# A change to a kernel

A Trainium2 kernel in raw Bass. Each change is traced through the code before it is run; then its result is given, and at the end why.

## The inputs

From the reference program:

~~~python
D_MODEL = 1024
BATCH = 1
SEQ = 512
DEPTH = 1
DEC_BATCH = 8
DEC_SEQ = 1
PAST_LEN = 4096
PAGE_SIZE = 128
MIX_WIDTH = D_MODEL
LRU_WIDTH = MIX_WIDTH // 2
LRU_HEADS = 8
LRU_HEAD_DIM = LRU_WIDTH // LRU_HEADS
CONV_WIDTH = 4
LRU_C = 8.0
MLA_WIDTH = MIX_WIDTH - LRU_WIDTH
MLA_HEADS = 8
QK_NOPE_DIM = 64
QK_ROPE_DIM = 32
QK_HEAD_DIM = QK_NOPE_DIM + QK_ROPE_DIM
V_HEAD_DIM = MLA_WIDTH // MLA_HEADS
Q_LORA_RANK = 256
KV_LORA_RANK = 128
ROPE_THETA = 10000.0
ATTN_SCALE = QK_HEAD_DIM ** -0.5
D_FF = 2816
FFN_CONV_WIDTH = 3
Q_BLOCK = 128
EPS = 1e-6
IN_COLS = 2 * LRU_WIDTH + Q_LORA_RANK + KV_LORA_RANK + QK_ROPE_DIM
IN_SPLITS = (LRU_WIDTH, 2 * LRU_WIDTH, 2 * LRU_WIDTH + Q_LORA_RANK,
             2 * LRU_WIDTH + Q_LORA_RANK + KV_LORA_RANK)
kernel_name = 'hymba_rglru_mla_convffn_adaln_step'
~~~

The reference program's inputs, by name, type and shape:

~~~text
x_prompt: float32 [1, 512, 1024]
x_sample: float32 [8, 1, 1024]
cache_kv_latent: float32 [1, 320, 128, 128]
cache_k_rope: float32 [1, 320, 128, 32]
state_lru_h: float32 [1, 8, 512]
state_lru_conv: float32 [1, 8, 3, 512]
state_ffn_conv: float32 [1, 8, 2, 5632]
page_table: int32 [8, 32]
c_prompt: float32 [1, 1024]
c_sample: float32 [8, 1024]
w_ada: float32 [1, 1024, 6144]
b_ada: float32 [1, 6144]
norm1_g: float32 [1, 1024]
w_in: float32 [1, 1024, 1440]
lru_conv_w: float32 [1, 4, 512]
lru_conv_b: float32 [1, 512]
lru_w_a: float32 [1, 8, 64, 64]
lru_b_a: float32 [1, 512]
lru_w_x: float32 [1, 8, 64, 64]
lru_b_x: float32 [1, 512]
lru_lambda: float32 [1, 512]
q_lora_norm_g: float32 [1, 256]
w_uq: float32 [1, 256, 768]
q_nope_norm_g: float32 [1, 64]
q_rope_norm_g: float32 [1, 32]
kv_lora_norm_g: float32 [1, 128]
k_rope_norm_g: float32 [1, 32]
w_ukv: float32 [1, 128, 1024]
k_nope_norm_g: float32 [1, 64]
lru_out_norm_g: float32 [1, 512]
mla_out_norm_g: float32 [1, 512]
w_o: float32 [1, 1024, 1024]
norm2_g: float32 [1, 1024]
w_up: float32 [1, 1024, 5632]
ffn_conv_w: float32 [1, 3, 5632]
ffn_conv_b: float32 [1, 5632]
w_down: float32 [1, 2816, 1024]
~~~

## The kernel

This version passes the check below. Parts that the changes do not touch are left out, as marked.

~~~python
from contextlib import ExitStack
import concourse.bass as bass
from concourse import mybir
F32 = mybir.dt.float32
I32 = mybir.dt.int32
ALU = mybir.AluOpType
ACT = mybir.ActivationFunctionType
AX = mybir.AxisListType
RMAX = bass.bass_isa.ReduceOp.max
P = 128
D = 1024
KT = D // P
NP, NS = 512, 8
T = NP + NS
H = T // 2
LT = 4
LW = LT * P
HEADS = 8
NOPE, ROPE, VD = 64, 32, 64
QK = NOPE + ROPE
KV = 128
QL = 256
IN = 2 * LW + QL + KV + ROPE
FF = 2816
FT = FF // P
PAGE = 128
PAGES = 32
POOL = 320
KTILES = PAGES + 1
EPS = 1e-6
SCALE = float(QK) ** -0.5
NEG = -1e30
LN2 = 0.6931471805599453
ROWS = {}
# ... lines 35 to 38 left out
    ROWS[_name] = _r
    _r += _n
NROWS = _r
CC = {}
_c = 0
for _name, _n in (("ident", P), ("ones", P), ("blk", P), ("perm", QK), ("mask", P), ("spread", P), ("cos", T),
                  ("sin", T), ("tail", 1)):
    CC[_name] = _c
    _c += _n
NCONST = _c
def constants():
    import numpy as np
    c = np.zeros((P, NCONST), np.float32)
# ... lines 52 to 68 left out
    ang = (pos[None, :] * inv[:, None]).astype(np.float32)
    c[NOPE:NOPE + half, CC["cos"]:CC["cos"] + T] = np.cos(ang)
    c[NOPE + half:QK, CC["cos"]:CC["cos"] + T] = np.cos(ang)
    c[NOPE:NOPE + half, CC["sin"]:CC["sin"] + T] = np.sin(ang)
    c[NOPE + half:QK, CC["sin"]:CC["sin"] + T] = np.sin(ang)
    c[1:, CC["tail"]] = NEG
    return c
class Steps:
    def __init__(self, eng, sem):
        self.eng, self.sem, self.n, self.base = eng, sem, 0, 0
    def did(self, ins):
        ins.then_inc(self.sem, 1)
        self.n += 1
        return self.base + self.n
    def need(self, v):
        self.eng.wait_ge(self.sem, v)
    def seq(self, ins):
        self.need(self.did(ins))
    def enter(self, i, per):
        self.start, self.base, self.n, self.per = self.n, self.n + i * per, 0, per
    def leave(self, laps):
        assert self.n == self.per, (self.n, self.per)
        self.n, self.base = self.start + laps * self.per, 0
J_PAR = 0
J_XT = J_PAR + 4
J_ADA1 = J_XT + KT
J_N1 = J_ADA1 + 8
J_WIN = J_N1 + 1
J_GATE = J_WIN + 12
J_NQ = J_GATE + 8
J_NKV = J_NQ + 1
J_KR = J_NKV + 1
J_NLRU = J_KR + 2
J_LOUT = J_NLRU + 1
J_ADA2 = J_LOUT + 7
J_HEAD = J_ADA2 + 16
POFF = [0, P, 3 * P, 6 * P]
TOFF = [0, 4 * P, 7 * P, 9 * P]
class HeadJobs:
    def __init__(self, e):
        b = J_HEAD + 7 * e
        self.q, self.qms, self.qrot, self.kn, self.kms, self.vw, self.qa = range(b, b + 7)
        self.s = [J_HEAD + 14 + 4 * e + n for n in range(4)]
        self.p = [J_HEAD + 22 + 4 * e + n for n in range(4)]
        self.pv = J_HEAD + 30 + e
HEAD_LAP = 32
J_SPREAD = J_HEAD + HEAD_LAP * (HEADS // 2)
J_DEC = J_SPREAD + 1
NG = 9
UNIT = 36
PV_AT = 5
# ... lines 120 to 132 left out
UJ = unit_jobs()
J_UNIT1 = J_DEC + UNIT - 1
J_PVLAST = J_UNIT1 + UNIT * (NS - 1)
J_VP = J_PVLAST + 1
J_NMLA = J_VP + 1
J_WO = J_NMLA + 1
J_N2 = J_WO + KT
J_FST = J_N2 + 1
J_UP = J_FST + 1
J_DOWN = J_UP + 2 * FT
J_Y = J_DOWN + KT
J_FT = J_Y + 5
def build(nc, t):
    with ExitStack() as ctx:
        def sb(name, shape, dt=F32):
            return ctx.enter_context(nc.sbuf_tensor(name, shape, dt))
        def sem(name):
            return ctx.enter_context(nc.semaphore(name))
        cst = sb("cst", [P, NCONST])
        par_rows = sb("par_rows", [P, 3, P])
        par = sb("par", [P, NROWS])
# ... lines 154 to 158 left out
        modT = sb("modT", [P, 48, 9])
        gmod = sb("gmod", [P, KT, 9])
        cT = sb("cT", [P, KT, 9])
        small = sb("small", [P, 64])
        RW = sb("RW", [P, 12288])
        RB = sb("RB", [P, 13200])
        ring = RW[:, 0:8192].rearrange("p (c k n) -> p c k n", c=4, k=KT)
        RA = RW[:, 8192:12288].rearrange("p (c k n) -> p c k n", c=4, k=KT)
        def sq_flat(a, n):
            return sq[:, :, :].rearrange("p k n -> p (k n)")[:, a:a + n]
        def C(name, w=P, rows=(0, P)):
            return cst[rows[0]:rows[1], CC[name]:CC[name] + w]
        ident, ones = C("ident"), C("ones")
        def pr(name, k=0, n=1, rows=(0, P)):
            return par[rows[0]:rows[1], ROWS[name] + k:ROWS[name] + k + n]
# ... lines 174 to 180 left out
        def take(n):
            nonlocal o
            o += n
            assert o <= 13200, o
            return RB[:, o - n:o]
        XX = take(LT * (3 + T)).rearrange("p (t n) -> p t n", t=LT)
        GG = take(LT * T).rearrange("p (t n) -> p t n", t=LT)
        XC = take(LT * T).rearrange("p (t n) -> p t n", t=LT)
        TA = take(LT * T).rearrange("p (t n) -> p t n", t=LT)
        TI = take(LT * T).rearrange("p (t n) -> p t n", t=LT)
        AA = take(LT * T).rearrange("p (t n) -> p t n", t=LT)
# ... lines 192 to 195 left out
        BD = sb("BD", [P, 2, LT, P])
# ... lines 197 to 209 left out
        QA = sb("QA", [P, NS, HEADS])
        QRS = sb("QRS", [P, NS, HEADS])
        QBD = sb("QBD", [P, NS, 4, HEADS])
        OL = sb("OL", [P, NS, HEADS])
        rden = sb("rden", [P, HEADS])[:, :]
        d8 = sb("d8", [P, KT, NS])
        wkn = sb("wkn", [P, HEADS * NOPE])
        ptab = sb("ptab", [1, NS * PAGES], I32)
        newrow = sb("newrow", [1, NS, KV + ROPE])
        o = 0
        latT = [take(4 * P) for _ in range(2)]
        krTt = [take(P) for _ in range(2)]
        sqd = [take(1024) for _ in range(2)]
        ssd = [take(KTILES * HEADS) for _ in range(2)]
# ... lines 224 to 232 left out
        lat = [RW[:, e * n_lat:(e + 1) * n_lat].rearrange("p (c d) -> p c d", c=KTILES) for e in range(2)]
        kr_ = [RW[:, 2 * n_lat + e * n_kr:2 * n_lat + (e + 1) * n_kr].rearrange("p (c d) -> p c d", c=36) for e in range(2)]
# ... lines 235 to 237 left out
        UW = 2 + T
        UU = [sq_flat(2 * UW * e, 2 * UW).rearrange("p (g n) -> p g n", g=2) for e in range(2)]
        CV = [sq_flat(4 * UW + T * g, T) for g in range(2)]
        GE = sq_flat(4 * UW + 2 * T, T)
        UT = sb("UT", [P, 2 * FT, 10])
        FS = sb("FS", [P, 2 * FT, 2 * NS])
# ... lines 244 to 246 left out
        ps = [ctx.enter_context(nc.psum_tensor(f"ps{i}", [P, 2, 512], F32)) for i in range(4)]
        psum_full = [sem(f"psum_full{i}") for i in range(4)]
        psum_free = [sem(f"psum_free{i}") for i in range(4)]
        def halves(j, rows=(0, P)):
            return ps[j % 4][rows[0]:rows[1], :, 0:H]
        def flat(j):
            return ps[j % 4][:, :, :].rearrange("p a b -> p (a b)")
        def two(ap):
            return ap.rearrange("p (a n) -> p a n", a=2)
        s_cst = sem("consts_in")
        s_par = sem("params_in")
        s_x = sem("x_in")
        s_ada = [sem(f"w_ada_in{i}") for i in range(4)]
        s_hp = sem("h_scaled")
        s_hd = sem("h_decode_done")
        s_tiny = sem("mult_argument_done")
        s_win = [sem(f"w_in_in{i}") for i in range(4)]
        s_bd = sem("gate_weights_in")
        s_bdz = sem("gate_weights_cleared")
        s_parz = sem("param_rows_cleared")
# ... lines 267 to 298 left out
        s_kn = sem("k_head_done")
        s_gq = sem("q_times_k_gain_done")
        s_nm = sem("row_max_done")
        s_p = sem("exp_done")
        s_pn = sem("probs_normed")
        s_pt = sem("page_table_in")
        s_lat = [sem(f"cache_in{e}") for e in range(2)]
        s_new = sem("new_token_rows_in")
        s_newc = sem("new_token_tile_done")
        s_clr = sem("new_token_tiles_cleared")
        s_tT = sem("latents_transposed_copied")
        s_sqd = sem("key_squares_done")
        s_sqr = sem("key_squares_summed")
# ... lines 312 to 327 left out
        s_wv = sem("value_weights_in")
# ... lines 329 to 339 left out
        def full(eng, j, lap=0):
            eng.wait_ge(psum_full[j % 4], j // 4 + 1 + lap)
        def claim(eng, j, lap=0):
            if j // 4 >= 1 or not isinstance(lap, int):
                eng.wait_ge(psum_free[j % 4], j // 4 + lap)
        def free_value(j, lap=0):
            return j // 4 + 1 + lap
        block = ctx.enter_context(nc.Block())
        @block.sync
        def _(sp):
            sp.dma_start(cst[:, :], t["consts"]).then_inc(s_cst, 16)
            x3 = t["x_prompt"].rearrange("b (a p) d -> p (b a) d", p=P)
            sp.dma_start(c_tok[0:1, :], t["c_prompt"]).then_inc(s_x, 16)
            sp.dma_start(c_tok[1:9, :], t["c_sample"]).then_inc(s_x, 16)
            sp.wait_ge(s_parz, 1)
            def rows(name, src, part=0):
                n = src.shape[0]
                sp.dma_start(par_rows[ROWS[name]:ROWS[name] + n, part, 0:src.shape[1]], src).then_inc(s_par, 16)
            for name in ("b_ada", "norm1_g", "lru_conv_b", "lru_b_a", "lru_b_x", "lru_lambda",
                         "q_lora_norm_g", "kv_lora_norm_g", "lru_out_norm_g", "mla_out_norm_g", "norm2_g"):
# ... lines 360 to 375 left out
            for c in range(4):
                sp.dma_start(ring[:, c, :, :], wa[:, :, c, :]).then_inc(s_ada[c], 16)
            for c in range(4):
                full(sp, J_ADA1 + c)
                sp.dma_start(ring[:, c, :, :], wa[:, :, 4 + c, :]).then_inc(s_ada[c], 16)
            wi = t["w_in"].rearrange("l (k p) n -> p (l k) n", p=P)
            for m in range(12):
# ... lines 383 to 393 left out
            for a in range(5):
                sp.wait_ge(psum_free[(J_LOUT + a) % 4], free_value(J_LOUT + a))
            sp.dma_start(t["o_kv_p"].rearrange("l b (a p) d -> p (l b a) d", p=P), otok[:, 0:4, 0:KV]).then_inc(s_out, 16)
            sp.dma_start(t["o_kr_p"].rearrange("l b (a p) d -> p (l b a) d", p=P), otok[:, 0:4, KV:KV + ROPE]).then_inc(s_out, 16)
            sp.dma_start(t["o_kv_s"].rearrange("l b s d -> (l b s) d"), otok[0:NS, 4, 0:KV]).then_inc(s_out, 16)
            sp.dma_start(t["o_kr_s"].rearrange("l b s d -> (l b s) d"), otok[0:NS, 4, KV:KV + ROPE]).then_inc(s_out, 16)
            for a in range(5, 7):
                sp.wait_ge(psum_free[(J_LOUT + a) % 4], free_value(J_LOUT + a))
            sp.dma_start(t["o_lru_h_p"].rearrange("l b w -> (l b) w"), lout[0:1, 0, :]).then_inc(s_out, 16)
            sp.dma_start(t["o_lru_h_s"].rearrange("l b w -> (l b) w"), lout[1:9, 0, :]).then_inc(s_out, 16)
            sp.dma_start(t["o_lru_conv_p"].rearrange("l b r w -> (l b r) w"), lout[0:3, 1, :]).then_inc(s_out, 16)
            sp.dma_start(t["o_lru_conv_s"][0, :, 2, :], lout[3:11, 1, :]).then_inc(s_out, 16)
            for c in range(4):
                sp.dma_start(ring[:, c, :, :], wa[:, :, 8 + c, :]).then_inc(s_ada[c], 16)
            with sp.Fori(1, 4) as i:
                for c in range(4):
                    full(sp, J_ADA2 + c, i - 1)
                    sp.dma_start(ring[:, c, :, :], wa[:, :, bass.ds(8 + c + 4 * i, 1), :]).then_inc(s_ada[c], 16)
            sp.dma_start(ptab[:, :], t["page_table"].rearrange("b (o n) -> o (b n)", o=1)).then_inc(s_pt, 16)
            sp.dma_start(newrow[0:1, :, :], otok[0:NS, 4, :]).then_inc(s_new, 16)
            wq = t["w_uq"].rearrange("l (k p) (h n) -> p (l k) h n", p=P, h=HEADS)
            wk = t["w_ukv"].rearrange("l p (h n) -> p (l h) n", h=HEADS)
            def head_weights(e, h):
                sp.dma_start(wuq[:, e, :, :], wq[:, :, h, :]).then_inc(s_hw[e], 16)
                sp.dma_start(wukv[:, e, :], wk[:, h, :]).then_inc(s_hw[e], 16)
            sp.dma_start(wkn[:, :].rearrange("p (h n) -> p h n", h=HEADS),
                         t["w_ukv"][0].rearrange("p (h n) -> p h n", h=HEADS)[:, :, 0:NOPE]).then_inc(s_wkn, 16)
            for e in range(2):
                head_weights(e, bass.ds(e, 1))
            with sp.Fori(1, HEADS // 2) as i:
                for e in range(2):
                    full(sp, HeadJobs(e).qa, HEAD_LAP // 4 * (i - 1))
                    head_weights(e, bass.ds(2 * i + e, 1))
            cl = t["cache_kv_latent"].rearrange("l n p d -> p (l n) d")
            ck = t["cache_k_rope"].rearrange("l n p d -> p (l n) d")
            sp.wait_ge(s_pt, 16)
            def pages(e, s):
                with sp.Fori(0, PAGES) as n:
                    page = sp.value_load(ptab[0:1, bass.ds(PAGES * s + n, 1)], min_val=0, max_val=POOL - 1)
                    sp.dma_start(lat[e][:, bass.ds(n, 1), :], cl[:, bass.ds(page, 1), :]).then_inc(s_lat[e], 16)
                    sp.dma_start(kr_[e][:, bass.ds(n, 1), :], ck[:, bass.ds(page, 1), :]).then_inc(s_lat[e], 16)
            full(sp, J_ADA2 + 15)
            pages(0, 0)
            pages(1, 1)
            for n in range(2, NS):
                full(sp, J_UNIT1 + UNIT * (n - 2) + UJ["pv", 0])
                pages(n % 2, n)
            sp.dma_start(wv, t["w_ukv"][0].rearrange("p (h n) -> p h n", h=HEADS)[:, :, NOPE:]).then_inc(s_wv, 16)
            wo = t["w_o"].rearrange("l (k p) n -> p (l k) n", p=P)
            full(sp, J_SPREAD)
            for m in range(KT):
                if m >= 4:
                    full(sp, J_WO + m - 4)
                sp.dma_start(woR[:, m % 4, :, :], wo[:, :, P * m:P * m + P]).then_inc(s_wo[m % 4], 16)
            full(sp, J_PVLAST)
            wu = t["w_up"].rearrange("l (k p) (g n) -> p (l k) g n", p=P, g=2)
            def up_weights(c, m):
                for g in range(2):
                    sp.dma_start(wup[:, c, KT * g:KT * g + KT, :], wu[:, :, g, m]).then_inc(s_wup[c], 16)
# ... lines 453 to 476 left out
            sp.wait_ge(s_out, 16 * 17)
        @block.gpsimd
        def _(pool):
            nc.gpsimd.memset(par_rows[:, :, :], 0.0).then_inc(s_parz, 1)
            nc.gpsimd.memset(BD[:, :, :, :], 0.0).then_inc(s_bdz, 1)
            nc.gpsimd.memset(QBD[:, :, :, :], 0.0).then_inc(s_bdz, 1)
            full(pool, J_ADA2 + 15)
            for e in range(2):
                nc.gpsimd.memset(lat[e][:, PAGES, :], 0.0).then_inc(s_clr, 1)
                nc.gpsimd.memset(kr_[e][:, PAGES:36, :], 0.0).then_inc(s_clr, 1)
            pool.wait_ge(s_clr, 4)
            pool.wait_ge(s_new, 16)
            def new_tile(e, s):
                nc.gpsimd.tensor_copy(lat[e][0:1, PAGES, :], newrow[0:1, s, 0:KV]).then_inc(s_newc, 1)
                nc.gpsimd.tensor_copy(kr_[e][0:1, PAGES, :], newrow[0:1, s, KV:KV + ROPE]).then_inc(s_newc, 1)
            def all_max(e, v):
                pool.wait_ge(s_mx, v)
                nc.gpsimd.partition_all_reduce(mx[e], mx[e], P, RMAX).then_inc(s_am, 1)
            new_tile(0, 0)
            new_tile(1, 1)
            for n in range(2, NS):
                all_max(n % 2, n - 1)
                full(pool, J_UNIT1 + UNIT * (n - 2) + UJ["pv", 0])
                new_tile(n % 2, n)
            all_max(0, NS - 1)
            all_max(1, NS)
            with pool.Fori(0, FT // 2) as i:
                for e in range(2):
                    for g in range(2):
                        pool.wait_ge(psum_free[(J_UP + 2 * e + g) % 4], free_value(J_UP + 2 * e + g, i))
                        nc.gpsimd.tensor_copy(UT[:, bass.ds(FT * g + 2 * i + e, 1), :], UU[e][:, g, NP:UW]).then_inc(s_ut, 1)
        @block.tensor
        def _(pe):
            mm = nc.tensor.matmul
            def tr(out, in_, n):
                return nc.tensor.transpose(out, in_, ident[0:n, 0:n])
            def both(j, lhsT, src, start, stop, rows=(0, P), lap=0):
                for h in range(2):
                    last = mm(ps[j % 4][rows[0]:rows[1], h, 0:H], lhsT, src[:, h * H:(h + 1) * H], start=start, stop=stop)
                return last
            pe.wait_ge(s_cst, 16)
            pe.wait_ge(s_par, 16 * 21)
            tr(flat(0)[:, 0:NROWS], par_rows[0:NROWS, 0, :], NROWS).then_inc(psum_full[0], 1)
# ... lines 520 to 538 left out
            for c in range(8):
                j = J_ADA1 + c
                claim(pe, j)
                pe.wait_ge(s_ada[c % 4], 16 * (c // 4 + 1))
                for m in range(2):
                    for k in range(KT):
# ... lines 545 to 547 left out
            def norm_sum(j, n, base, first=0):
                claim(pe, j)
                for k in range(n):
                    pe.wait_ge(s_sq, base + k + 1)
                    last = both(j, ones, sq[:, first + k, :], k == 0, k == n - 1)
                last.then_inc(psum_full[j % 4], 1)
            norm_sum(J_N1, KT, 0)
            for m in range(12):
                j = J_WIN + m
                rows = (0, P) if m < 11 else (NOPE, QK)
                w = P if m < 11 else ROPE
                claim(pe, j)
                pe.wait_ge(s_win[m % 4], 16 * (m // 4 + 1))
                for k in range(KT):
                    if m == 0:
                        pe.wait_ge(s_h, k + 1)
                        pe.wait_ge(s_hd, 1)
                    last = both(j, RA[:, m % 4, k, 0:w], hT[:, k, :], k == 0, k == KT - 1, rows)
                last.then_inc(psum_full[j % 4], 1)
            pe.wait_ge(s_bd, 64)
            for g in range(2):
                for k in range(LT):
                    j = J_GATE + g * LT + k
                    claim(pe, j)
                    pe.wait_ge(s_xc, k + 1)
                    both(j, BD[:, g, k, :], XC[:, k, :], True, True).then_inc(psum_full[j % 4], 1)
            norm_sum(J_NQ, 2, KT)
            norm_sum(J_NKV, 1, KT + 2, 2)
            R = (NOPE, QK)
            j = J_KR
            claim(pe, j)
            pe.wait_ge(s_sq, KT + 4)
            both(j, C("blk", QK, R)[:, NOPE:QK], sq[NOPE:QK, 3, :], True, True, R).then_inc(psum_full[j % 4], 1)
            j = J_KR + 1
            claim(pe, j)
            pe.wait_ge(s_kr, 1)
            both(j, C("perm", QK, R)[:, NOPE:QK], krT[NOPE:QK, :], True, True, R).then_inc(psum_full[j % 4], 1)
            norm_sum(J_NLRU, LT, KT + 4, 4)
            pe.wait_ge(s_kr, 2)
            pe.wait_ge(s_kvn, 1)
            for a in range(5):
                j = J_LOUT + a
                n = P if a < 4 else NS
                claim(pe, j)
                tr(flat(j)[0:n, 0:KV], kvT[:, P * a:P * a + n], P)
                mm(flat(j)[0:n, KV:KV + ROPE], krT[NOPE:QK, P * a:P * a + n], C("ident", QK, R)[:, NOPE:QK],
                   start=True, stop=True).then_inc(psum_full[j % 4], 1)
            pe.wait_ge(s_lrud, 1)
            for n, (src, c0, w) in enumerate(((TA, NP - 1, 9), (XX, NP, 11))):
                j = J_LOUT + 5 + n
                claim(pe, j)
                for k in range(LT):
                    last = tr(flat(j)[0:w, P * k:P * k + P], src[:, k, c0:c0 + w], P)
                last.then_inc(psum_full[j % 4], 1)
            with pe.Fori(0, 4) as i:
                for c in range(4):
                    j = J_ADA2 + c
                    claim(pe, j, i)
                    pe.wait_ge(s_ada[c], 48 + 16 * i)
                    for m in range(2):
                        for k in range(KT):
                            last = mm(flat(j)[:, 9 * m:9 * m + 9], ring[:, c, k, P * m:P * m + P], cT[:, k, :],
                                      start=(k == 0), stop=(k == KT - 1))
                    last.then_inc(psum_full[j % 4], 1)
            pe.wait_ge(s_ql, 2)
            with pe.Fori(0, HEADS // 2) as i:
                lap = HEAD_LAP // 4 * i
                for e in range(2):
                    J, b = HeadJobs(e), hb[e]
                    nth = 2 * i + e + 1
# ... lines 618 to 623 left out
                    pe.wait_ge(s_qsq, nth)
                    both(J.qms, C("blk", QK, (0, QK)), sq[0:QK, 2 * e, :], True, True, (0, QK)).then_inc(psum_full[J.qms % 4], 1)
                    pe.wait_ge(s_cst, 16)
                    claim(pe, J.qrot, lap)
                    pe.wait_ge(s_qn, nth)
                    both(J.qrot, C("perm", QK, R)[:, NOPE:QK], b["q"][NOPE:QK, :], True, True, R).then_inc(psum_full[J.qrot % 4], 1)
                    claim(pe, J.kn, lap)
                    mm(flat(J.kn)[0:NOPE, 0:NP], wukv[:, e, 0:NOPE], kvT[:, 0:NP], start=True, stop=True).then_inc(psum_full[J.kn % 4], 1)
                    claim(pe, J.kms, lap)
                    pe.wait_ge(s_ksq, nth)
                    mm(flat(J.kms)[:, 0:NP], C("blk", P, (0, NOPE)), sq[0:NOPE, 4 + 2 * e, 0:NP], start=True,
                       stop=True).then_inc(psum_full[J.kms % 4], 1)
                    claim(pe, J.vw, lap)
                    for a in range(4):
# ... lines 638 to 660 left out
                for e in range(2):
# ... lines 662 to 665 left out
                    for a in range(4):
                        last = mm(flat(J.pv)[VD * e:VD * e + VD, P * a:NP], b["v"][:, VD * a:VD * a + VD],
                                  b["pt"][:, TOFF[a]:TOFF[a] + NP - P * a], start=(a == 0), stop=(a == 3))
                    last.then_inc(psum_full[J.pv % 4], 1)
            j = J_SPREAD
            claim(pe, j)
            pe.wait_ge(s_qr, HEADS)
            mm(flat(j)[:, 0:NS * HEADS], C("spread", P, R), QRS[NOPE:QK, :, :], start=True, stop=True).then_inc(psum_full[j % 4], 1)
            pe.wait_ge(s_qbd, 1)
            pe.wait_ge(s_wkn, 16)
            def jobs_of(base, lap):
                return (lambda kind, g: base + UJ[kind, g] - (1 if base == J_DEC and UJ[kind, g] > UJ["pv", 0] else 0)), lap
            def pv(j, lap, e, v):
                claim(pe, j, lap)
                pe.wait_ge(s_pd, v)
                for n in range(KTILES):
                    mm(flat(j)[:, 0:HEADS], lat[e][:, n, :], snd[e][:, HEADS * n:HEADS * n + HEADS], start=(n == 0), stop=(n == KTILES - 1))
                mm(flat(j)[:, 512:512 + HEADS], ones, pd[e], start=True, stop=True).then_inc(psum_full[j % 4], 1)
            def unit(base, lap, e, s, v):
                jj, _ = jobs_of(base, lap)
                s_ = s if isinstance(s, int) else bass.ds(s, 1)
                def transposes(g):
                    j = jj("t", g)
                    claim(pe, j, lap)
                    if g == 0:
                        pe.wait_ge(s_lat[e], 512 * (v + 1 - e))
                    if g == NG - 1:
                        pe.wait_ge(s_newc, 2 * v)
                    for n in range(4 if g < NG - 1 else 1):
                        tr(flat(j)[:, P * n:P * n + P], lat[e][:, 4 * g + n, :], P)
                    tr(flat(j)[:, 512:512 + P], kr_[e][:, 4 * g:4 * g + 4, :].rearrange("p c d -> p (c d)"), P).then_inc(psum_full[j % 4], 1)
                transposes(0)
                for g in range(NG):
# ... lines 699 to 711 left out
                    for n in range(tiles):
                        mm(flat(j)[:, HEADS * n:HEADS * n + HEADS], latT[g % 2][:, P * n:P * n + P], QA[:, s_, :], start=True, stop=True)
                    mm(flat(j)[:, 512:512 + 4 * HEADS], krTt[g % 2], QBD[:, s_, :, :], start=True, stop=True).then_inc(psum_full[j % 4], 1)
                    if g == PV_AT and base != J_DEC:
                        pv(jj("pv", 0), lap, 1 - e, v - 1)
# ... lines 717 to 781 left out
        def _(act):
            A = nc.scalar.activation
            st = Steps(act, s_act)
            def rstd(j, width, rows=(0, P), lap=0, dst=None):
                full(act, j, lap)
                dst = rs[rows[0]:rows[1], :] if dst is None else dst
                A(two(dst), halves(j, rows), ACT.Ln, bias=epsc[rows[0]:rows[1], :], scale=1.0 / width).then_inc(psum_free[j % 4], 1)
                act.wait_ge(psum_free[j % 4], free_value(j, lap))
                return A(dst, dst, ACT.Exp, scale=-0.5)
# ... lines 791 to 843 left out
            def copy_out(j, dst, src, lap=0):
                full(act, j, lap)
                A(dst, src, ACT.Copy).then_inc(psum_free[j % 4], 1)
                act.wait_ge(psum_free[j % 4], free_value(j, lap))
# ... lines 848 to 869 left out
            def rstd_keys(e, v):
                act.wait_ge(s_sqr, 17 * v)
                A(ssd[e], ssd[e], ACT.Ln, bias=epsc, scale=1.0 / NOPE).then_inc(s_act2, 1)
                act.wait_ge(s_act2, v)
                A(ssd[e], ssd[e], ACT.Exp, scale=-0.5).then_inc(s_drs, 1)
            def probs(e, v):
                act.wait_ge(s_sh, v)
                A(snd[e], snd[e], ACT.Exp, scale=SCALE).then_inc(s_dp, 1)
            def unit(base, lap, e, v):
                jj = lambda kind, g: base + UJ[kind, g] - (1 if base == J_DEC and UJ[kind, g] > UJ["pv", 0] else 0)
                def latents(g):
                    j = jj("t", g)
                    full(act, j, lap)
                    n = 4 * P if g < NG - 1 else P
                    A(latT[g % 2][:, 0:n], flat(j)[:, 0:n], ACT.Copy).then_inc(s_tT, 1)
                    A(krTt[g % 2], flat(j)[:, 512:512 + P], ACT.Copy).then_inc(psum_free[j % 4], 1)
# ... lines 886 to 919 left out
            for k in range(KT):
                act.wait_ge(s_hp, KT + k + 1)
                A(hT[:, k, 0:NP], hT[:, k, 0:NP], ACT.Identity, bias=modT[:, 3 * KT + k, 0:1], scale=gmod[:, k, 0:1]).then_inc(s_h, 1)
            act.wait_ge(s_pads, 2)
            with act.Fori(0, FT // 2) as i:
# ... lines 925 to 939 left out
        def _(dve):
            V = nc.vector
            st = Steps(dve, s_dve)
            MUL, ADD, SUB = ALU.mult, ALU.add, ALU.subtract
            def copy_out(j, dst, src, ready=None):
                full(dve, j)
                V.tensor_copy(dst, src).then_inc(psum_free[j % 4], 1)
                dve.wait_ge(psum_free[j % 4], free_value(j))
            st.did(V.memset(small[:, 0:1], EPS))
            st.did(V.memset(small[:, 1:2], 0.0))
            dve.wait_ge(s_silu, 1)
            V.scalar_tensor_tensor(c_tok, c_th, 1.0, c_tok, ADD, MUL).then_inc(s_silu, 1)
            copy_out(0, par[:, :], flat(0)[:, 0:NROWS])
            copy_out(1, fpar[:, :], flat(1)[:, 0:8 * FT])
            full(dve, 2)
            st.did(V.tensor_copy(stT[:, :], flat(2)[:, 0:96]))
            V.tensor_copy(h0T[:, :], flat(2)[:, 96:128]).then_inc(psum_free[2], 1)
            full(dve, 3)
            V.tensor_scalar(cT[:, :, :], flat(3)[:, 0:72].rearrange("p (k n) -> p k n", n=9), 0.5, None, MUL).then_inc(psum_free[3], 1)
            lam = pr("lru_lambda", 0, 4)
            st.seq(V.tensor_scalar(small[:, 36:40], lam, -1.0, None, MUL))
# ... lines 961 to 977 left out
            st.need(v)
            V.tensor_scalar(small[:, 24:28], pr("lru_b_x", 0, 4), 0.5, None, MUL).then_inc(s_sp, 1)
            for c in range(8):
                j = J_ADA1 + c
                full(dve, j)
                V.tensor_tensor(modT[:, 2 * c:2 * c + 2, :], flat(j)[:, 0:18].rearrange("p (m n) -> p m n", n=9),
                                pr("b_ada", 2 * c, 2).unsqueeze(2).to_broadcast([P, 2, 9]), ADD).then_inc(psum_free[j % 4], 1)
            for c in range(4, 8):
                dve.wait_ge(psum_free[(J_ADA1 + c) % 4], free_value(J_ADA1 + c))
            st.seq(V.tensor_scalar(gmod[:, :, :], modT[:, KT:2 * KT, :], 1.0, None, ADD))
            st.seq(V.tensor_tensor(gmod[:, :, :], gmod[:, :, :], pr("norm1_g", 0, KT).unsqueeze(2).to_broadcast([P, KT, 9]), MUL))
            dve.wait_ge(s_rs, 1)
            for k in range(KT):
                V.tensor_tensor(hT[:, k, :], xT[:, k, :], rs[:, :], MUL).then_inc(s_hp, 1)
            dve.wait_ge(s_hp, KT)
            st.seq(V.tensor_tensor(hT[:, :, NP:T], hT[:, :, NP:T], gmod[:, :, 1:9], MUL))
            V.tensor_tensor(hT[:, :, NP:T], hT[:, :, NP:T], modT[:, 0:KT, 1:9], ADD).then_inc(s_hd, 1)
            full(dve, J_WIN)
            v = st.did(V.memset(XX[:, :, 0:3], 0.0))
            for k in range(LT):
                j = J_WIN + k
                full(dve, j)
                V.tensor_copy(two(XX[:, k, 3:3 + T]), halves(j)).then_inc(psum_free[j % 4], 1)
            st.need(v)
            for tap in range(4):
                for k in range(LT):
                    w = pr("lru_conv_w", 4 * tap + k)
                    x = XX[:, k, tap:tap + NP]
                    if tap == 0:
                        dve.wait_ge(psum_free[(J_WIN + k) % 4], free_value(J_WIN + k))
                        v = st.did(V.tensor_scalar(XC[:, k, 0:NP], x, w, pr("lru_conv_b", k), MUL, ADD))
                    else:
# ... lines 1010 to 1016 left out
                other = pr("lru_conv_b", 0, 4).unsqueeze(2).to_broadcast([P, LT, NS]) if tap == 0 else dec
                ins = V.tensor_tensor(dec, tmp, other, ADD)
                if tap < 3:
                    st.seq(ins)
                else:
                    ins.then_inc(s_xc, 4)
            for k in range(LT):
                j = J_GATE + LT + k
                dve.wait_ge(psum_free[j % 4], free_value(j))
            dve.wait_ge(s_xc, 4)
            v = st.did(V.scalar_tensor_tensor(TI[:, :, :], TI[:, :, :], 1.0, XC[:, :, :], ADD, MUL))
            dve.wait_ge(s_ta, 4)
            V.tensor_scalar(TA[:, :, :], TA[:, :, :], 1e-18, None, ALU.max).then_inc(s_tiny, 1)
            dve.wait_ge(s_lru, 1)
            V.scalar_tensor_tensor(TA[:, :, :], TA[:, :, :], LN2, sq[:, 4:8, :], ADD, SUB).then_inc(s_tiny, 1)
            dve.wait_ge(s_lru, 2)
            st.seq(V.memset(TA[:, :, 0:1], 1.0))
            st.seq(V.scalar_tensor_tensor(TI[:, :, :], TI[:, :, :], 0.5, TA[:, :, :], MUL, MUL))
# ... lines 1035 to 1040 left out
            for k in range(LT):
                dve.wait_ge(psum_free[(J_WIN + LT + k) % 4], free_value(J_WIN + LT + k))
            V.tensor_tensor(XC[:, :, :], TA[:, :, :], GG[:, :, :], MUL).then_inc(s_lrud, 1)
            dve.wait_ge(s_rs, 2)
            for k in range(2):
                V.scalar_tensor_tensor(qlT[:, k, :], qlT[:, k, :], pr("q_lora_norm_g", k), sq[:, 0, :], MUL, MUL).then_inc(s_ql, 1)
            dve.wait_ge(s_rs, 3)
            V.scalar_tensor_tensor(kvT[:, :], kvT[:, :], pr("kv_lora_norm_g"), sq[:, 1, :], MUL, MUL).then_inc(s_kvn, 1)
            dve.wait_ge(s_rs, 4)
            R = (NOPE, QK)
            kr = krT[NOPE:QK, :]
            V.scalar_tensor_tensor(kr, kr, pr("gk", 0, 1, R), sq[NOPE:QK, 2, :], MUL, MUL).then_inc(s_kr, 1)
            dve.wait_ge(s_kr, 1)
            j = J_KR + 1
            full(dve, j)
            V.tensor_tensor(two(qrot[NOPE:QK, :]), halves(j, R), two(C("sin", T, R)), MUL).then_inc(psum_free[j % 4], 1)
            st.seq(V.tensor_tensor(kr, kr, C("cos", T, R), MUL))
            dve.wait_ge(psum_free[j % 4], free_value(j))
            V.tensor_tensor(kr, kr, qrot[NOPE:QK, :], ADD).then_inc(s_kr, 1)
            dve.wait_ge(s_rs, 5)
            for k in range(LT):
                V.scalar_tensor_tensor(hT[:, k, :], XC[:, k, :], pr("lru_out_norm_g", k), rs[:, :], MUL, MUL).then_inc(s_mix, 1)
            for a in range(5):
                j = J_LOUT + a
                n = P if a < 4 else NS
                full(dve, j)
                V.tensor_copy(otok[0:n, a, :], flat(j)[0:n, 0:KV + ROPE]).then_inc(psum_free[j % 4], 1)
            for n, w in enumerate((9, 11)):
                j = J_LOUT + 5 + n
                full(dve, j)
                V.tensor_copy(lout[0:w, n, :], flat(j)[0:w, 0:LW]).then_inc(psum_free[j % 4], 1)
            with dve.Fori(0, 4) as i:
                for c in range(4):
                    j = J_ADA2 + c
                    full(dve, j, i)
                    m = 16 + 2 * c + 8 * i
                    V.tensor_tensor(modT[:, bass.ds(m, 2), :], flat(j)[:, 0:18].rearrange("p (m n) -> p m n", n=9),
                                    par[:, bass.ds(ROWS["b_ada"] + m, 2)].unsqueeze(2).to_broadcast([P, 2, 9]), ADD).then_inc(psum_free[j % 4], 1)
            for e in range(2):
                V.tensor_copy(hb[e]["k"][NOPE:QK, :], krT[NOPE:QK, 0:NP]).then_inc(s_krk, 1)
            N0 = (0, NOPE)
            with dve.Fori(0, HEADS // 2) as i:
                lap = HEAD_LAP // 4 * i
                st.enter(i, 16)
                for e in range(2):
# ... lines 1086 to 1088 left out
                    dve.wait_ge(s_qrs, nth)
                    V.scalar_tensor_tensor(q, q, pr("gq", 0, 1, (0, QK)), sq[0:QK, 2 * e + 1, :], MUL, MUL).then_inc(s_qn, 1)
                    dve.wait_ge(s_qn, nth)
                    V.tensor_scalar(b["gq"][0:NOPE, :], b["q"][0:NOPE, NP:T], pr("gk", 0, 1, N0), None, MUL).then_inc(s_gq, 1)
                    full(dve, J.qrot, lap)
                    V.tensor_tensor(two(qrot[NOPE:QK, :]), halves(J.qrot, R), two(C("sin", T, R)), MUL).then_inc(psum_free[J.qrot % 4], 1)
                    st.seq(V.tensor_tensor(qr, qr, C("cos", T, R), MUL))
                    dve.wait_ge(psum_free[J.qrot % 4], free_value(J.qrot, lap))
                    st.seq(V.tensor_tensor(qr, qr, qrot[NOPE:QK, :], ADD))
                    V.tensor_copy(QRS[NOPE:QK, :, bass.ds(2 * i + e, 1)], b["q"][NOPE:QK, NP:T].unsqueeze(2)).then_inc(s_qr, 1)
                    dve.wait_ge(s_krs, nth)
                    k = b["k"][0:NOPE, :]
                    V.scalar_tensor_tensor(k, k, pr("gk", 0, 1, N0), sq[0:NOPE, 5 + 2 * e, 0:NP], MUL, MUL).then_inc(s_kn, 1)
                    full(dve, J.vw, lap)
                    v = st.did(V.tensor_copy(b["v"], flat(J.vw)[:, 0:4 * VD]))
# ... lines 1104 to 1152 left out
            def by_key(x):
                return x.rearrange("p (c h) -> p c h", h=HEADS)
            def scores_max(e, v):
                dve.wait_ge(s_drs, v)
                dve.wait_ge(s_snc, 9 * v)
                V.tensor_tensor(snd[e], snd[e], ssd[e], MUL).then_inc(s_sm, 1)
                dve.wait_ge(s_sm, 3 * v - 2)
                V.tensor_tensor(snd[e], snd[e], srd[e], ADD).then_inc(s_sm, 1)
                dve.wait_ge(s_sm, 3 * v - 1)
                last = snd[e][:, HEADS * PAGES:HEADS * KTILES]
                V.tensor_scalar(last, last, C("tail", 1), None, ADD).then_inc(s_sm, 1)
                dve.wait_ge(s_sm, 3 * v)
                V.tensor_reduce(mx[e], snd[e].rearrange("p (c h) -> p h c", h=HEADS), AX.X, ALU.max).then_inc(s_mx, 1)
            def shift(e, v):
                dve.wait_ge(s_am, v)
                V.tensor_tensor(by_key(snd[e]), by_key(snd[e]), mx[e].unsqueeze(1).to_broadcast([P, KTILES, HEADS]), SUB).then_inc(s_sh, 1)
            def prob_sums(e, v):
                dve.wait_ge(s_dp, v)
                V.tensor_reduce(pd[e], snd[e].rearrange("p (c h) -> p h c", h=HEADS), AX.X, ADD).then_inc(s_pd, 1)
            def finish(j, lap, s, v):
                full(dve, j, lap)
                V.reciprocal(rden, flat(j)[:, 512:512 + HEADS]).then_inc(s_rd, 1)
                dve.wait_ge(s_rd, v)
                V.tensor_tensor(OL[:, s, :], flat(j)[:, 0:HEADS], rden, MUL).then_inc(psum_free[j % 4], 1)
# ... lines 1177 to 1218 left out
            def residual(j, m, gate, done, nth):
                g = modT[:, gate + m, 0:1]
                full(dve, j)
                b0, b1 = ps[j % 4][:, 0, 0:H], ps[j % 4][:, 1, 0:NP - H]
                V.tensor_tensor(d8[:, m, :], ps[j % 4][:, 1, NP - H:H], modT[:, gate + m, 1:9], MUL).then_inc(s_d8, 1)
                v = st.did(V.scalar_tensor_tensor(xT[:, m, 0:H], b0, g, xT[:, m, 0:H], MUL, ADD))
                V.scalar_tensor_tensor(xT[:, m, H:NP], b1, g, xT[:, m, H:NP], MUL, ADD).then_inc(psum_free[j % 4], 1)
                dve.wait_ge(s_d8, nth)
                st.need(v)
                dve.wait_ge(psum_free[j % 4], free_value(j))
                V.tensor_tensor(xT[:, m, NP:T], xT[:, m, NP:T], d8[:, m, :], ADD).then_inc(done, 1)
# ... lines 1230 to 1278 left out
_INS = ["x_prompt", "x_sample", "cache_kv_latent", "cache_k_rope", "state_lru_h", "state_lru_conv", "state_ffn_conv",
# ... lines 1280 to 1283 left out
_OUTS = [("o_y_p", (1, NP, D)), ("o_y_s", (NS, 1, D)), ("o_kv_p", (1, 1, NP, KV)), ("o_kr_p", (1, 1, NP, ROPE)),
# ... lines 1285 to 1287 left out
def kernel(**inputs):
# ... lines 1289 to 1296 left out
    for name, a in arrays.items():
        t[name] = nc.dram_tensor(name, a.shape, mybir.dt.from_np(a.dtype), kind="ExternalInput").ap()
    for name, shape in _OUTS:
        t[name] = nc.dram_tensor(name, shape, F32, kind="ExternalOutput").ap()
# ... lines 1301 to 1304 left out
~~~

## The check

Each version is built for the chip and then run in the instruction-level simulator with its race detector on. The run must end, and the outputs must be finite and agree with the reference within bounds. A version can fail by a data race, a semaphore race, a deadlock, NaN or inf, wrong values, a read of memory that it has not written, or a refusal by the build. The simulator fills memory that was never written with NaN and refuses most reads of bytes that still belong to an earlier tile.

## Change 1, to the kernel above

~~~diff
--- before.py
+++ after.py
@@ -42,7 +42,7 @@
 CC = {}
 _c = 0
 for _name, _n in (("ident", P), ("ones", P), ("blk", P), ("perm", QK), ("mask", P), ("spread", P), ("cos", T),
-                  ("sin", T), ("tail", 1)):
+                  ("sin", T), ("tail", 1), ("quarter", 1)):
     CC[_name] = _c
     _c += _n
 NCONST = _c
@@ -72,6 +72,7 @@
     c[NOPE:NOPE + half, CC["sin"]:CC["sin"] + T] = np.sin(ang)
     c[NOPE + half:QK, CC["sin"]:CC["sin"] + T] = np.sin(ang)
     c[1:, CC["tail"]] = NEG
+    c[:, CC["quarter"]] = q % 4
     return c
 class Steps:
     def __init__(self, eng, sem):
@@ -94,14 +95,17 @@
 J_ADA1 = J_XT + KT
 J_N1 = J_ADA1 + 8
 J_WIN = J_N1 + 1
-J_GATE = J_WIN + 12
-J_NQ = J_GATE + 8
+J_ADA2 = [J_WIN + 12]
+J_GATE = J_ADA2[0] + 1
+J_ADA2.append(J_GATE + 8)
+J_NQ = J_ADA2[1] + 1
 J_NKV = J_NQ + 1
 J_KR = J_NKV + 1
 J_NLRU = J_KR + 2
-J_LOUT = J_NLRU + 1
-J_ADA2 = J_LOUT + 7
-J_HEAD = J_ADA2 + 16
+J_ADA2.append(J_NLRU + 1)
+J_LOUT = J_ADA2[2] + 1
+J_ADA2.append(J_LOUT + 7)
+J_HEAD = J_ADA2[3] + 1
 POFF = [0, P, 3 * P, 6 * P]
 TOFF = [0, 4 * P, 7 * P, 9 * P]
 class HeadJobs:
@@ -214,7 +218,8 @@
         rden = sb("rden", [P, HEADS])[:, :]
         d8 = sb("d8", [P, KT, NS])
         wkn = sb("wkn", [P, HEADS * NOPE])
-        ptab = sb("ptab", [1, NS * PAGES], I32)
+        page_of = sb("page_of", [P, NS], I32)
+        row_of = sb("row_of", [P, NS], I32)
         newrow = sb("newrow", [1, NS, KV + ROPE])
         o = 0
         latT = [take(4 * P) for _ in range(2)]
@@ -257,6 +262,7 @@
         s_par = sem("params_in")
         s_x = sem("x_in")
         s_ada = [sem(f"w_ada_in{i}") for i in range(4)]
+        s_ada2 = [sem(f"w_ada_second_in{i}") for i in range(4)]
         s_hp = sem("h_scaled")
         s_hd = sem("h_decode_done")
         s_tiny = sem("mult_argument_done")
@@ -302,6 +308,8 @@
         s_p = sem("exp_done")
         s_pn = sem("probs_normed")
         s_pt = sem("page_table_in")
+        s_row = sem("cache_rows_known")
+        s_ada_used = sem("w_ada_chunks_used")
         s_lat = [sem(f"cache_in{e}") for e in range(2)]
         s_new = sem("new_token_rows_in")
         s_newc = sem("new_token_tile_done")
@@ -348,6 +356,8 @@
         @block.sync
         def _(sp):
             sp.dma_start(cst[:, :], t["consts"]).then_inc(s_cst, 16)
+            for r in range(4):
+                sp.dma_start(page_of[r:P:4, :], t["page_table"].rearrange("b n -> n b"), allow_slow_non_contiguous=True).then_inc(s_pt, 16)
             x3 = t["x_prompt"].rearrange("b (a p) d -> p (b a) d", p=P)
             sp.dma_start(c_tok[0:1, :], t["c_prompt"]).then_inc(s_x, 16)
             sp.dma_start(c_tok[1:9, :], t["c_sample"]).then_inc(s_x, 16)
@@ -403,13 +413,6 @@
             sp.dma_start(t["o_lru_h_s"].rearrange("l b w -> (l b) w"), lout[1:9, 0, :]).then_inc(s_out, 16)
             sp.dma_start(t["o_lru_conv_p"].rearrange("l b r w -> (l b r) w"), lout[0:3, 1, :]).then_inc(s_out, 16)
             sp.dma_start(t["o_lru_conv_s"][0, :, 2, :], lout[3:11, 1, :]).then_inc(s_out, 16)
-            for c in range(4):
-                sp.dma_start(ring[:, c, :, :], wa[:, :, 8 + c, :]).then_inc(s_ada[c], 16)
-            with sp.Fori(1, 4) as i:
-                for c in range(4):
-                    full(sp, J_ADA2 + c, i - 1)
-                    sp.dma_start(ring[:, c, :, :], wa[:, :, bass.ds(8 + c + 4 * i, 1), :]).then_inc(s_ada[c], 16)
-            sp.dma_start(ptab[:, :], t["page_table"].rearrange("b (o n) -> o (b n)", o=1)).then_inc(s_pt, 16)
             sp.dma_start(newrow[0:1, :, :], otok[0:NS, 4, :]).then_inc(s_new, 16)
             wq = t["w_uq"].rearrange("l (k p) (h n) -> p (l k) h n", p=P, h=HEADS)
             wk = t["w_ukv"].rearrange("l p (h n) -> p (l h) n", h=HEADS)
@@ -424,23 +427,9 @@
                 for e in range(2):
                     full(sp, HeadJobs(e).qa, HEAD_LAP // 4 * (i - 1))
                     head_weights(e, bass.ds(2 * i + e, 1))
-            cl = t["cache_kv_latent"].rearrange("l n p d -> p (l n) d")
-            ck = t["cache_k_rope"].rearrange("l n p d -> p (l n) d")
-            sp.wait_ge(s_pt, 16)
-            def pages(e, s):
-                with sp.Fori(0, PAGES) as n:
-                    page = sp.value_load(ptab[0:1, bass.ds(PAGES * s + n, 1)], min_val=0, max_val=POOL - 1)
-                    sp.dma_start(lat[e][:, bass.ds(n, 1), :], cl[:, bass.ds(page, 1), :]).then_inc(s_lat[e], 16)
-                    sp.dma_start(kr_[e][:, bass.ds(n, 1), :], ck[:, bass.ds(page, 1), :]).then_inc(s_lat[e], 16)
-            full(sp, J_ADA2 + 15)
-            pages(0, 0)
-            pages(1, 1)
-            for n in range(2, NS):
-                full(sp, J_UNIT1 + UNIT * (n - 2) + UJ["pv", 0])
-                pages(n % 2, n)
+            full(sp, J_SPREAD)
             sp.dma_start(wv, t["w_ukv"][0].rearrange("p (h n) -> p h n", h=HEADS)[:, :, NOPE:]).then_inc(s_wv, 16)
             wo = t["w_o"].rearrange("l (k p) n -> p (l k) n", p=P)
-            full(sp, J_SPREAD)
             for m in range(KT):
                 if m >= 4:
                     full(sp, J_WO + m - 4)
@@ -480,7 +469,25 @@
             nc.gpsimd.memset(par_rows[:, :, :], 0.0).then_inc(s_parz, 1)
             nc.gpsimd.memset(BD[:, :, :, :], 0.0).then_inc(s_bdz, 1)
             nc.gpsimd.memset(QBD[:, :, :, :], 0.0).then_inc(s_bdz, 1)
-            full(pool, J_ADA2 + 15)
+            wa = t["w_ada"].rearrange("l (k p) (c n) -> p (l k) c n", p=P, n=256)
+            for c in range(16):
+                if c < 4:
+                    full(pool, J_ADA1 + 4 + c)
+                elif c % 4 == 3:
+                    full(pool, J_ADA2[c // 4 - 1])
+                else:
+                    pool.wait_ge(s_ada_used, 3 * (c // 4 - 1) + c % 4 + 1)
+                nc.gpsimd.dma_start(ring[:, c % 4, :, :], wa[:, :, 8 + c, :]).then_inc(s_ada2[c % 4], 16)
+            cl = t["cache_kv_latent"].rearrange("l n (r k) d -> (l n r) (k d)", r=4)
+            ck = t["cache_k_rope"].rearrange("l n (r k) d -> (l n r) (k d)", r=4)
+            def cached(e, s):
+                at = bass.IndirectOffsetOnAxis(ap=row_of[:, s:s + 1], axis=0)
+                nc.gpsimd.indirect_dma_start(lat[e][:, 0:PAGES, :].rearrange("p c d -> p (c d)"), None, cl, at).then_inc(s_lat[e], 16)
+                nc.gpsimd.indirect_dma_start(kr_[e][:, 0:PAGES, :].rearrange("p c d -> p (c d)"), None, ck, at).then_inc(s_lat[e], 16)
+            full(pool, J_ADA2[3])
+            pool.wait_ge(s_row, 1)
+            cached(0, 0)
+            cached(1, 1)
             for e in range(2):
                 nc.gpsimd.memset(lat[e][:, PAGES, :], 0.0).then_inc(s_clr, 1)
                 nc.gpsimd.memset(kr_[e][:, PAGES:36, :], 0.0).then_inc(s_clr, 1)
@@ -497,6 +504,7 @@
             for n in range(2, NS):
                 all_max(n % 2, n - 1)
                 full(pool, J_UNIT1 + UNIT * (n - 2) + UJ["pv", 0])
+                cached(n % 2, n)
                 new_tile(n % 2, n)
             all_max(0, NS - 1)
             all_max(1, NS)
@@ -551,6 +559,18 @@
                     pe.wait_ge(s_sq, base + k + 1)
                     last = both(j, ones, sq[:, first + k, :], k == 0, k == n - 1)
                 last.then_inc(psum_full[j % 4], 1)
+            def ada2(n):
+                j = J_ADA2[n]
+                claim(pe, j)
+                for c in range(4):
+                    pe.wait_ge(s_ada2[c], 16 * (n + 1))
+                    for m in range(2):
+                        for k in range(KT):
+                            last = mm(flat(j)[:, 9 * (2 * c + m):9 * (2 * c + m) + 9], ring[:, c, k, P * m:P * m + P], cT[:, k, :],
+                                      start=(k == 0), stop=(k == KT - 1))
+                            if m == 1 and k == KT - 1 and c < 3:
+                                last.then_inc(s_ada_used, 1)
+                last.then_inc(psum_full[j % 4], 1)
             norm_sum(J_N1, KT, 0)
             for m in range(12):
                 j = J_WIN + m
@@ -564,6 +584,7 @@
                         pe.wait_ge(s_hd, 1)
                     last = both(j, RA[:, m % 4, k, 0:w], hT[:, k, :], k == 0, k == KT - 1, rows)
                 last.then_inc(psum_full[j % 4], 1)
+            ada2(0)
             pe.wait_ge(s_bd, 64)
             for g in range(2):
                 for k in range(LT):
@@ -571,6 +592,7 @@
                     claim(pe, j)
                     pe.wait_ge(s_xc, k + 1)
                     both(j, BD[:, g, k, :], XC[:, k, :], True, True).then_inc(psum_full[j % 4], 1)
+            ada2(1)
             norm_sum(J_NQ, 2, KT)
             norm_sum(J_NKV, 1, KT + 2, 2)
             R = (NOPE, QK)
@@ -583,6 +605,7 @@
             pe.wait_ge(s_kr, 1)
             both(j, C("perm", QK, R)[:, NOPE:QK], krT[NOPE:QK, :], True, True, R).then_inc(psum_full[j % 4], 1)
             norm_sum(J_NLRU, LT, KT + 4, 4)
+            ada2(2)
             pe.wait_ge(s_kr, 2)
             pe.wait_ge(s_kvn, 1)
             for a in range(5):
@@ -599,16 +622,7 @@
                 for k in range(LT):
                     last = tr(flat(j)[0:w, P * k:P * k + P], src[:, k, c0:c0 + w], P)
                 last.then_inc(psum_full[j % 4], 1)
-            with pe.Fori(0, 4) as i:
-                for c in range(4):
-                    j = J_ADA2 + c
-                    claim(pe, j, i)
-                    pe.wait_ge(s_ada[c], 48 + 16 * i)
-                    for m in range(2):
-                        for k in range(KT):
-                            last = mm(flat(j)[:, 9 * m:9 * m + 9], ring[:, c, k, P * m:P * m + P], cT[:, k, :],
-                                      start=(k == 0), stop=(k == KT - 1))
-                    last.then_inc(psum_full[j % 4], 1)
+            ada2(3)
             pe.wait_ge(s_ql, 2)
             with pe.Fori(0, HEADS // 2) as i:
                 lap = HEAD_LAP // 4 * i
@@ -688,7 +702,7 @@
                     j = jj("t", g)
                     claim(pe, j, lap)
                     if g == 0:
-                        pe.wait_ge(s_lat[e], 512 * (v + 1 - e))
+                        pe.wait_ge(s_lat[e], 16 * (v + 1 - e))
                     if g == NG - 1:
                         pe.wait_ge(s_newc, 2 * v)
                     for n in range(4 if g < NG - 1 else 1):
@@ -947,6 +961,9 @@
                 dve.wait_ge(psum_free[j % 4], free_value(j))
             st.did(V.memset(small[:, 0:1], EPS))
             st.did(V.memset(small[:, 1:2], 0.0))
+            dve.wait_ge(s_cst, 16)
+            dve.wait_ge(s_pt, 64)
+            V.tensor_scalar(row_of[:, :], page_of[:, :], 4.0, C("quarter", 1), MUL, ADD).then_inc(s_row, 1)
             dve.wait_ge(s_silu, 1)
             V.scalar_tensor_tensor(c_tok, c_th, 1.0, c_tok, ADD, MUL).then_inc(s_silu, 1)
             copy_out(0, par[:, :], flat(0)[:, 0:NROWS])
@@ -992,6 +1009,11 @@
             dve.wait_ge(s_hp, KT)
             st.seq(V.tensor_tensor(hT[:, :, NP:T], hT[:, :, NP:T], gmod[:, :, 1:9], MUL))
             V.tensor_tensor(hT[:, :, NP:T], hT[:, :, NP:T], modT[:, 0:KT, 1:9], ADD).then_inc(s_hd, 1)
+            def ada2(n):
+                j, m = J_ADA2[n], 16 + 8 * n
+                full(dve, j)
+                V.tensor_tensor(modT[:, m:m + 8, :], flat(j)[:, 0:72].rearrange("p (m n) -> p m n", n=9),
+                                pr("b_ada", m, 8).unsqueeze(2).to_broadcast([P, 8, 9]), ADD).then_inc(psum_free[j % 4], 1)
             full(dve, J_WIN)
             v = st.did(V.memset(XX[:, :, 0:3], 0.0))
             for k in range(LT):
@@ -1020,11 +1042,13 @@
                     st.seq(ins)
                 else:
                     ins.then_inc(s_xc, 4)
+            ada2(0)
             for k in range(LT):
                 j = J_GATE + LT + k
                 dve.wait_ge(psum_free[j % 4], free_value(j))
             dve.wait_ge(s_xc, 4)
             v = st.did(V.scalar_tensor_tensor(TI[:, :, :], TI[:, :, :], 1.0, XC[:, :, :], ADD, MUL))
+            ada2(1)
             dve.wait_ge(s_ta, 4)
             V.tensor_scalar(TA[:, :, :], TA[:, :, :], 1e-18, None, ALU.max).then_inc(s_tiny, 1)
             dve.wait_ge(s_lru, 1)
@@ -1060,6 +1084,7 @@
             dve.wait_ge(s_rs, 5)
             for k in range(LT):
                 V.scalar_tensor_tensor(hT[:, k, :], XC[:, k, :], pr("lru_out_norm_g", k), rs[:, :], MUL, MUL).then_inc(s_mix, 1)
+            ada2(2)
             for a in range(5):
                 j = J_LOUT + a
                 n = P if a < 4 else NS
@@ -1069,13 +1094,7 @@
                 j = J_LOUT + 5 + n
                 full(dve, j)
                 V.tensor_copy(lout[0:w, n, :], flat(j)[0:w, 0:LW]).then_inc(psum_free[j % 4], 1)
-            with dve.Fori(0, 4) as i:
-                for c in range(4):
-                    j = J_ADA2 + c
-                    full(dve, j, i)
-                    m = 16 + 2 * c + 8 * i
-                    V.tensor_tensor(modT[:, bass.ds(m, 2), :], flat(j)[:, 0:18].rearrange("p (m n) -> p m n", n=9),
-                                    par[:, bass.ds(ROWS["b_ada"] + m, 2)].unsqueeze(2).to_broadcast([P, 2, 9]), ADD).then_inc(psum_free[j % 4], 1)
+            ada2(3)
             for e in range(2):
                 V.tensor_copy(hb[e]["k"][NOPE:QK, :], krT[NOPE:QK, 0:NP]).then_inc(s_krk, 1)
             N0 = (0, NOPE)
~~~

### Trace

1. Hunks in order.
 - `CC` gains `("quarter", 1)`, filled with `q % 4`.
 - `J_ADA2` becomes a list of four jobs, and the later numbers move.
 - `ptab` goes; `page_of` and `row_of`, [128, 8] int32, come.
 - New semaphores: `s_ada2[4]`, `s_row`, `s_ada_used`.
 - SP: four page-table loads raise `s_pt`; the second `w_ada` loads and the `pages` loops go; `full(sp, J_SPREAD)` moves above the `wv` load.
 - Pool: sixteen `ring` loads, then indirect loads of `lat` and `kr_` (`cached`).
 - PE: `ada2(0..3)` at four places; the `s_lat` wait becomes `16 * (v + 1 - e)`.
 - DVE: `row_of`, and `ada2(0..3)` writing eight `modT` columns each.

2. Job numbers. `J_WIN` = 21, so `J_ADA2[0]` = 33, `J_GATE` = 34, `J_ADA2[1]` = 42, `J_NQ` = 43, `J_NKV` = 44, `J_KR` = 45, `J_NLRU` = 47, `J_ADA2[2]` = 48, `J_LOUT` = 49, `J_ADA2[3]` = 56, `J_HEAD` = 57. Before, `J_HEAD` was 69. Both are 1 mod 4 and the difference is 12, so every later job keeps its slot with counts lower by 3. PE emits jobs in this order: WIN, ada2(0), GATE, ada2(1), NQ, NKV, KR, NLRU, ada2(2), LOUT, ada2(3), heads.

3. Can a slot claim deadlock? Job 33 claims the slot of job 29, a WIN job. Gate job 37 needs job 33 freed by DVE `ada2(0)`, which stands after the last `ins.then_inc(s_xc, 4)`; none of the printed waits before it is on a gate job. Job 42 needs gate 38. Job 46 needs 42, freed in `ada2(1)`, ahead of the `s_ta` wait. Job 48 needs 44. Job 52 (LOUT+3) needs 48, freed by DVE `ada2(2)` before its LOUT copies. Job 56 needs 52, and job 60 needs 56, freed by `ada2(3)` before the heads. DVE order matches PE order at every one, so no cycle shows. ACT's gate and norm lines are left out; the hunks leave them as they were.

4. Ring loads. For c = 0..3 Pool waits `full(pool, J_ADA1 + 4 + c)`, the last earlier reader of that chunk. c = 4, 5, 6 wait for `s_ada_used` 1, 2, 3, raised by the last matmul of chunks 0, 1, 2 in ada2(0); c = 7 waits for job 33 full, raised by chunk 3. c = 8 waits for 4, c = 11 for job 42, c = 12 for 7, c = 14 for 9, c = 15 for job 48. PE waits `16 * (n + 1)` on `s_ada2[c]`. A second load on the same semaphore is issued only after the first was consumed, so partial increments cannot mix. PE matmuls complete in program order by the Trainium skill's TensorE page, so the `s_ada_used` counts identify their chunks.

5. Overlap of `ring` and w_in weights: `ring` is RW 0:8192 and `RA` is 8192:12288, disjoint. Other aliases of RW in left-out lines are not known; the earlier ring users printed are ADA1 and ADA2 alone.

6. PSUM in `ada2`: columns `9 * (2 * c + m)` run to 72, in one bank. Does each `start=True` destroy earlier groups? The Trainium skill's PSUM page says that it clears bits over the bank, not data. Each group finishes its eight k steps before the next begins, so earlier sums stand. DVE adds `pr("b_ada", m, 8)` with m = 16, 24, 32, 40; columns 16..47 are filled, as before.

7. Page table. `page_of[r:P:4, :]` receives a [32, 8] view of the transposed table, four times, covering all 128 partitions: partition 4i + r holds page i. DVE waits `s_pt` 64, the sum of all four, and `s_cst` 16. `row_of` = 4 * page + p % 4, at most 4*319 + 3 = 1279, exact in fp32. The vector page lets a stream and a [P, 1] scalar be converted from their own dtypes. That `q` is the index 0..127 sits in left-out `constants` lines. The partition step is in dim 0, so the DMA rule on later dims is not touched. Strided reads cost descriptors, and the call names that with `allow_slow_non_contiguous=True`.

8. Gather. `cl` is viewed as 1280 rows of 32*128 = 4096 elements, `ck` as 1280 rows of 1024. Destinations are 32*128 and 32*32 per partition, so shapes agree. Partition p, slot c now holds token 32p + c instead of 128c + p. Does that change values? Latents and rope keys use the same permutation, scores and sums run over all keys, and the only tile-specific mask printed, `tail`, touches tile 32, which `new_tile` still fills. Softmax over keys is order-free, so the result stands.

9. Cache counts: each `cached` raises `s_lat[e]` by 32. Unit s = 0 has v = 1, e = 0: wait 32. s = 1, v = 2, e = 1: wait 32. s = 2, v = 3: wait 64. s = 7, v = 8, e = 1: wait 128, four loads. The old 512 per step equalled 32 pages times 16, so the form agrees. Both loads are needed for each total.

10. Overwrite of `lat`: the first loads follow `full(pool, J_ADA2[3])`, after PE's last ring and RA reads, and `s_row`, which orders the index read. `cached(n % 2, n)` follows the full of the job holding the previous unit's PV on that buffer, the same condition SP used. The memsets hit tile 32 onward, disjoint from 0:PAGES. Loads now land during the heads; a head buffer in RW would clash, but the removed guard for pages was ADA2 alone and Pool already cleared tile 32 there at that time.

11. SP moves. `head_weights` no longer follows ADA2 waits, but it still follows the `psum_free` waits for LOUT+5 and +6, after PE read `TA` and `XX` and after DVE's earlier `XC` reads. `wv` and the first four `woR` loads are now issued during decode instead of after unit 7's pages. Could they hit live head data? `full(sp, J_SPREAD)` now precedes both; PE's head matmuls are then done, and PE waited `s_qr` for all heads. The exact `wv` and `woR` offsets are left out; if `take` placed them with the decode buffers they are disjoint from those.

12. Pool order: can Pool's ring waits starve others? SP needs only `s_parz` and `s_bdz`, issued first. `s_new` comes from SP after LOUT, which does not need later Pool work beyond chunk loads already issued. No cycle. Space shrinks: 1024 B of `ptab` go for 64 B plus 4 B of constants.

13. Weighing: no fault is established. The riskiest new access is the indirect load into `lat`, closed by `full(pool, J_ADA2[3])` first and by the PV `full` before each reuse. Residual risk is the earlier `woR` and `wv` writes, with unseen placements, against `full(sp, J_SPREAD)`. The forecast is a pass.

Verdict before the run: it passes the check (chance of passing: 79 in 100).

### Result

The version passed the check.

## Why change 1 passed

A near version failed with a data race:

~~~text
RaceCondition: Single-core race (core 0)
READ(RB) without proper synchronization with prior op WRITE(RB) that updates value_weights_in to 16, but this READ only waited on value_weights_in >= 0. The prior op is SDMA packets on HWDGE queue of SP (qSPDynamicHW) engines 0,1,2,3,4,5,6,7,8,9,10,11,12,13,14,15 (#82 on engine 0).
Prior Instruction I-184 :  SP DMACopy out=[dt.float32@RB_set+4944:[[13200, 128], [64, 8], [1, 64]]] in=[dt.float32@w_ukv_set+64:[[128, 1024], [1, 1], [1, 64]]] queue=qSPDynamicHW mode=Copy oob_is_err=True cce_op=AluOpType.bypass single_packet=False ant_dge_precooked=False  update:S[value_weights_in]+=16
[cut]
~~~

From that version to this one:

~~~diff
--- before.py
+++ after.py
@@ -428,7 +428,7 @@
                     full(sp, HeadJobs(e).qa, HEAD_LAP // 4 * (i - 1))
                     head_weights(e, bass.ds(2 * i + e, 1))
+            full(sp, J_SPREAD)
             sp.dma_start(wv, t["w_ukv"][0].rearrange("p (h n) -> p h n", h=HEADS)[:, :, NOPE:]).then_inc(s_wv, 16)
             wo = t["w_o"].rearrange("l (k p) n -> p (l k) n", p=P)
-            full(sp, J_SPREAD)
             for m in range(KT):
                 if m >= 4:
~~~

The riskiest move is the `wv` load, which now starts far earlier. In the passing kernel it sat behind `pages`, whose last wait was `full(sp, J_UNIT1 + UNIT * (n - 2) + UJ["pv", 0])` with n = 7, well into decode. Deleting the page loops deletes that wait with them.

In the near version SP issued `wv` straight after the head-weight loop, whose last waits, i = 3, cover only `qa` of lap 2; lap 3 could still be running. The message names I-184, the DMA into `RB` at 4944 that raises `value_weights_in`, against a read of `RB` that waited for `value_weights_in >= 0`. The message cuts off before naming the reader; likely it is a head-phase read of an overlapping buffer.

Moving `full(sp, J_SPREAD)` above the load is the only difference. PE signals that job after all head laps and after `pe.wait_ge(s_qr, HEADS)`, so the DMA starts behind the head matmuls. The rule comes from the message: an engine's read that is not ordered after the DMA's completion must be ordered before its issue.

Decode buffers are a separate matter: the passing order already let `wv` and the first four `woR` loads go out with units 6 and 7 unfinished.

The trace in hindsight. The forecast was right. Step 11 decided it, through `full(sp, J_SPREAD)`, though step 13 ranked the `lat` loads as riskier.

Step 10 is false in "the removed guard for pages was ADA2 alone": SP also ran the head-weight loop first, so the pages followed `full(sp, HeadJobs(e).qa, HEAD_LAP // 4 * (i - 1))` up to i = 3.

Step 9 is false in "four loads": 128 / 16 is eight DMAs, from four `cached` calls.

Step 11's decode conclusion rested on a guess about `take`. Steps 3, 5, 7, 10 and 12 leaned on left-out lines. The pass settles the open overlap doubts of steps 5, 10 and 11 for the simulator; a chip run is not run.

To carry over. When a deleted block of DMA loops held the waits in front of a later load on the same queue, check which wait still holds that load back from earlier readers of the bytes it overwrites.
